# A change to a kernel

A Trainium2 kernel in Tile for eight cores. Each change is traced through the code before it is run; then its result is given, and at the end why.

## The inputs

From the reference program:

~~~python
D_MODEL = 2048
BATCH = 1
SEQ = 256
DEPTH = 1
MLA_HEADS = 8
MLA_Q_RANK = 512
MLA_KV_RANK = 256
MLA_NOPE_DIM = 128
MLA_ROPE_DIM = 64
MLA_V_DIM = 128
MLA_QK_DIM = MLA_NOPE_DIM + MLA_ROPE_DIM
MLA_Q_BLOCK = 128
MOBA_HEADS = 8
MOBA_HEAD_DIM = 128
MOBA_BLOCK = 256
MOBA_TOPK = 3
MOBA_Q_CHUNK = 32
MLA_WIDTH = MLA_HEADS * MLA_V_DIM
MOBA_WIDTH = MOBA_HEADS * MOBA_HEAD_DIM
MIX_WIDTH = MLA_WIDTH + MOBA_WIDTH
IN_SPLITS = (MLA_Q_RANK, MLA_KV_RANK, MLA_ROPE_DIM, MOBA_WIDTH, MOBA_WIDTH, MOBA_WIDTH)
IN_PROJ_DIM = sum(IN_SPLITS)
FFN_DIM = 5632
ROPE_THETA = 10000.0
NORM_EPS = 1e-6
NEG_INF = -1e30
kernel_name = "hymba_mla_moba_macaron_block"
_drawn_inputs = setup_float32
def setup_float32(seed: int = 0) -> dict:
    key = jax.random.key(0)
    ks = jax.random.split(key, 24)
    def w(k, fan_in, fan_out):
        return jax.random.normal(k, (DEPTH, fan_in, fan_out), jnp.float32) * fan_in ** -0.5
    def g(k, n):
        return 1.0 + 0.02 * jax.random.normal(k, (DEPTH, n), jnp.float32)
    return {
        "x": jax.random.normal(ks[0], (BATCH, SEQ, D_MODEL), jnp.float32),
        "ffn1_pre_g": g(ks[1], D_MODEL),
        "ffn1_w_gate": w(ks[2], D_MODEL, FFN_DIM),
        "ffn1_w_up": w(ks[3], D_MODEL, FFN_DIM),
        "ffn1_w_down": w(ks[4], FFN_DIM, D_MODEL),
        "ffn1_post_g": g(ks[5], D_MODEL),
        "mix_pre_g": g(ks[6], D_MODEL),
        "w_in": w(ks[7], D_MODEL, IN_PROJ_DIM),
        "mla_q_norm_g": g(ks[8], MLA_Q_RANK),
        "mla_kv_norm_g": g(ks[9], MLA_KV_RANK),
        "mla_w_uq": w(ks[10], MLA_Q_RANK, MLA_HEADS * MLA_QK_DIM),
        "mla_w_ukv": w(ks[11], MLA_KV_RANK, MLA_HEADS * (MLA_NOPE_DIM + MLA_V_DIM)),
        "mla_out_g": g(ks[12], MLA_WIDTH),
        "moba_out_g": g(ks[13], MOBA_WIDTH),
        "w_out": w(ks[14], MIX_WIDTH, D_MODEL),
        "mix_post_g": g(ks[15], D_MODEL),
        "ffn2_pre_g": g(ks[16], D_MODEL),
        "ffn2_w_gate": w(ks[17], D_MODEL, FFN_DIM),
        "ffn2_w_up": w(ks[18], D_MODEL, FFN_DIM),
        "ffn2_w_down": w(ks[19], FFN_DIM, D_MODEL),
        "ffn2_post_g": g(ks[20], D_MODEL),
    }
def setup_float32(seed=0):
    import zlib
    import numpy as np
    out = dict(_drawn_inputs(seed))
    spreads = {}
    factors = {'ffn1_pre_g': 3.056,
     'ffn1_post_g': 4.423,
     'mla_q_norm_g': 6.387,
     'mla_kv_norm_g': 4.056,
     'mla_out_g': 22.667,
     'moba_out_g': 21.73,
     'mix_post_g': 10.629,
     'ffn2_pre_g': 19.875,
     'ffn2_post_g': 35.069}
    for name, (base, spread) in spreads.items():
        noise = np.random.default_rng([zlib.crc32(name.encode()), seed]).standard_normal(out[name].shape)
        drawn = base * np.exp(spread * noise) if base else spread * noise
        out[name] = __import__('jax').numpy.asarray(drawn.astype(out[name].dtype))
    for name, factor in factors.items():
        out[name] = (out[name] * factor).astype(out[name].dtype)
    return out
def setup_inputs():
    return {k: jnp.asarray(v).astype(jnp.bfloat16) for k, v in setup_float32(0).items()}
~~~

## The kernel

This version passes the check below. Parts that the changes do not touch are left out, as marked.

~~~python
import contextlib
import heapq
import numpy as np
import ml_dtypes
from concourse import mybir
import concourse.bass as bass
BF = mybir.dt.bfloat16
F16 = mybir.dt.float16
F32 = mybir.dt.float32
I32 = mybir.dt.int32
AF = mybir.ActivationFunctionType
ALU = mybir.AluOpType
AXC = ("core_a", "core_b", "hbm")
GROUP = [list(range(8))]
EPS = 1e-6
NEG = -1e30
CHUNKS = [(0, 256), (256, 256), (512, 192)]
def input_shard_spec():
    return {
        "ffn1_w_gate": (None, None, AXC),
        "ffn1_w_up": (None, None, AXC),
        "ffn1_w_down": (None, AXC, None),
# ... lines 23 to 31 left out
def _consts():
    ident = np.eye(128, dtype=np.float32)
    rot = np.zeros((128, 128), np.float32)
    for m in range(64):
        rot[m + 64, m] = -1.0
        rot[m, m + 64] = 1.0
    kst = np.zeros((128, 128), np.float32)
    for m in range(32):
        kst[m, m] = kst[m + 32, m + 32] = 1.0
        kst[m + 32, m + 64] = -1.0
        kst[m, m + 96] = 1.0
    mask = np.where(np.arange(128)[None, :] <= np.arange(128)[:, None], 0.0, NEG)
    dup = np.kron(np.ones((2, 2)), np.eye(64))
    cb = np.concatenate([ident, rot, kst, mask, dup], axis=1).astype(ml_dtypes.bfloat16)
    def tables(dim):
        inv = (1.0 / (10000.0 ** (np.arange(0, dim, 2, dtype=np.float32) / dim))).astype(np.float32)
        ang = np.arange(256, dtype=np.float32)[None, :] * inv[:, None]
        c = np.concatenate([np.cos(ang), np.cos(ang)], axis=0)
        s = np.concatenate([np.sin(ang), np.sin(ang)], axis=0)
        return c, s
    blk = np.kron(np.eye(16), np.ones((8, 8))) / 4096.0
    m16 = np.kron(np.eye(16), np.ones((8, 1)))
    c1, s1 = tables(128)
    c2, s2 = tables(64)
    cf = np.concatenate([c1, s1, blk, m16, np.concatenate([c2, s2], axis=0)], axis=1)
    return cb, cf.astype(np.float32)
class _Sched:
    def __init__(self):
        self.free = {"P": 0.0, "V": 0.0, "A": 0.0}
        self.ev, self.blocked, self.heap, self.n = {}, {}, [], 0
    def spawn(self, gen, t, bias=0.0):
        heapq.heappush(self.heap, (t + bias, self.n, t, bias, gen))
        self.n += 1
    def signal(self, key, t):
        self.ev[key] = t
        for g, t0, bias in self.blocked.pop(key, []):
            self.spawn(g, max(t, t0), bias)
    def run(self):
        while self.heap:
            _, _, t, bias, g = heapq.heappop(self.heap)
            self.now = t
            while True:
                try:
                    k, v, *w = g.send(None)
# ... lines 76 to 80 left out
                if k == "E":
                    if v in self.ev:
                        if self.ev[v] <= t:
                            continue
                        t = self.ev[v]
                    else:
                        self.blocked.setdefault(v, []).append((g, t, bias))
                        break
                elif k == "T":
# ... lines 90 to 99 left out
def kernel(tc, ins, outs):
# ... lines 101 to 105 left out
    E = mybir.EngineType
    with contextlib.ExitStack() as st:
        st.enter_context(tc.manual_schedule(engines={E.PE, E.Activation, E.DVE, E.Pool, E.SP}))
        wp = st.enter_context(tc.sbuf_pool(name="w", bufs=1))
        ap = st.enter_context(tc.sbuf_pool(name="a", bufs=2))
        pp = st.enter_context(tc.psum_pool(name="ps", bufs=5))
        def big(h, name):
            return pp.tile([128, 512], F32, name=f"{name}_{h}", tag="big", bufs=4)
        def T(h, shape, dt, name, tag, bufs):
            return ap.tile(shape, dt, name=f"{name}_{h}", tag=f"{tag}_{h}", bufs=bufs)
        def misc(h, shape, dt, name):
            return pp.tile(shape, dt, name=f"{name}_{h}", tag=f"misc_{h}", bufs=2)
        chain = []
        def load(out, in_, ahead=6):
            i = nc.sync.dma_start(out=out, in_=in_)
            if len(chain) >= ahead:
                tc.add_manual_dep(
                    i.ins, chain[-ahead].ins.name,
                    mybir.DependencyInfo(mybir.DependencyClass.Sync, mybir.DependencyReason.DATA),
                    reason="dma throttle")
            chain.append(i)
            return i
        S1 = [wp.tile([128, 1040], F32, name=f"S1_{h}") for h in range(2)]
        S2 = [wp.tile([128, 1152], F32, name=f"S2_{h}") for h in range(2)]
        CT = [wp.tile([128, 8, 128], F16, name=f"CT_{h}") for h in range(2)]
        YR = [wp.tile([128, 256], F16, name=f"YR_{h}") for h in range(2)]
# ... lines 132 to 134 left out
        RV = [b16(S1[h]).rearrange("p (r f) -> p r f", r=8) for h in range(2)]
        HT32 = [S1[h][:].rearrange("p (r f) -> p r f", r=8) for h in range(2)]
        HT = [S1[h][:].bitcast(F16).rearrange("p (r f) -> p r f", r=8) for h in range(2)]
# ... lines 138 to 140 left out
        OG = [b16(S2[h]).rearrange("p (r f) -> p r f", r=8) for h in range(2)]
        cb = wp.tile([128, 640], BF, name="cb")
        ident, rot, kst, mask, dup = (cb[:, i * 128:(i + 1) * 128] for i in range(5))
        grow = wp.tile([16, 128], BF, name="grow")
        grow2 = wp.tile([8, 128], BF, name="grow2")
# ... lines 146 to 149 left out
        def ffn_weights(n):
            gs, us, ds = [], [], []
            for k in range(16):
                gs.append(wp.tile([128, 704], BF, name=f"g{n}_{k}", tag="wgu", bufs=37))
                us.append(wp.tile([128, 704], BF, name=f"u{n}_{k}", tag="wgu", bufs=37))
            for k in range(12):
                ds.append(dz[k // 6] if k % 6 == 5 else wp.tile([128, 1024], BF, name=f"d{n}_{k}", tag="wd", bufs=16))
            return gs, us, ds
        dz = [wp.tile([128, 1024], BF, name=f"dz{i}") for i in range(2)]
# ... lines 159 to 162 left out
        def load_gu(n, W, k, ahead=6):
            rows = slice(k * 128, (k + 1) * 128)
            load(W[0][k][:], ins[f"ffn{n}_w_gate"][0, rows, :], ahead)
            load(W[1][k][:], ins[f"ffn{n}_w_up"][0, rows, :], ahead)
        def load_d(n, W, i, ahead=6):
            j, k = divmod(i, 6)
            r = 128 if k < 5 else 64
            load(W[2][i][0:r, :], ins[f"ffn{n}_w_down"][0, k * 128:k * 128 + r, j * 1024:(j + 1) * 1024], ahead)
# ... lines 171 to 177 left out
        LATE, SMALL = 3, 6
        load(cb[:, 128:640], cb_d[:, 128:640], SMALL)
        cf = wp.tile([128, 912], F32, name="cf")
        load(cf[:], cf_d[:, :], SMALL)
        cosT, sinT, blk, m16, cmT = cf[:, 0:256], cf[:, 256:512], cf[:, 512:640], cf[:, 640:656], cf[:, 656:912]
        xr = []
        for h in range(2):
            t = wp.tile([128, 256], BF, name=f"xr{h}")
# ... lines 186 to 188 left out
        for nm in ("ffn1_post_g", "mix_pre_g", "mix_post_g", "ffn2_pre_g", "ffn2_post_g"):
            t = wp.tile([128, 256], BF, name="gv_" + nm)
            load(t[:], ins[nm][0, :].rearrange("(q f) -> q f", f=256).unsqueeze(0).to_broadcast([16, 8, 256]), SMALL)
            gvec[nm] = t
        load(grow2[0:4, :], ins["mla_q_norm_g"][0, :].rearrange("(k p) -> k p", p=128), SMALL)
        load(grow2[4:6, :], ins["mla_kv_norm_g"][0, :].rearrange("(k p) -> k p", p=128), SMALL)
        load(grow2[6:7, :], ins["mla_out_g"][0:1, :], SMALL)
        load(grow2[7:8, :], ins["moba_out_g"][0:1, :], SMALL)
        w_uq = wp.tile([128, 4, 192], BF, name="w_uq")
        load(w_uq[:], ins["mla_w_uq"][0].rearrange("(k p) f -> p k f", p=128), SMALL)
        w_ukv = wp.tile([128, 2, 256], BF, name="w_ukv")
        load(w_ukv[:], ins["mla_w_ukv"][0].rearrange("(k p) f -> p k f", p=128), SMALL)
        w_lat = wp.tile([128, 16, 128], BF, name="w_lat")
        w_q = wp.tile([128, 16, 128], BF, name="w_q")
        w_k = wp.tile([128, 16, 128], BF, name="w_k")
        w_v = wp.tile([128, 16, 128], BF, name="w_v")
# ... lines 205 to 207 left out
        w_o = wp.tile([128, 16, 256], BF, name="w_o")
        for i in range(4):
            load(w_o[:, i * 4:(i + 1) * 4, :], ins["w_out"][0, i * 512:(i + 1) * 512, :].rearrange("(k p) f -> p k f", p=128), LATE)
        for k in range(16):
            load_gu(2, W2, k, LATE)
        for i in range(12):
            if i % 6 < 5:
                load_d(2, W2, i, LATE)
        S = _Sched()
        P = lambda d, l=0.2: ("P", d, l)
        V = lambda d, l=0.13: ("V", d, l)
        A = lambda d, l=0.13: ("A", d, l)
        X = lambda d: ("X", d)
        mm = nc.tensor.matmul
        dve = nc.vector
        ident16 = wp.tile([128, 128], F16, name="ident16")
        ones = wp.tile([128, 1], BF, name="ones")
        dve.memset(ones[:], 1.0)
        ones_q = wp.tile([128, 1], BF, name="ones_q")
        dve.memset(ones_q[:], 0.5 / 512)
        ones_kv = wp.tile([128, 1], BF, name="ones_kv")
        dve.memset(ones_kv[:], 0.5 / 256)
        ones_d = wp.tile([128, 1], F32, name="ones_d")
        dve.memset(ones_d[:], 0.5 / 2048)
        epscol = wp.tile([128, 1], F32, name="epscol")
        dve.memset(epscol[:], 256 * EPS)
        onecol = wp.tile([128, 1], F32, name="onecol")
        dve.memset(onecol[:], 256.0)
        us2 = [wp.tile([128, 144], F32, name=f"us2_{h}") for h in range(2)]
        for h in range(2):
            dve.memset(us2[h][:], 0.0)
        hb3 = [wp.tile([128, 256], BF, name=f"hb3_{h}") for h in range(2)]
        for h in range(2):
            dve.memset(hb3[h][:], 0.0)
        gT = wp.tile([128, 24], F32, name="gT")
        w_uqs = wp.tile([128, 4, 256], F16, name="w_uqs")
        w_ukvs = wp.tile([128, 2, 256], F16, name="w_ukvs")
        gh = {nm: wp.tile([128, 256], F32, name="gh_" + nm) for nm in ("ffn1_post_g", "ffn2_post_g", "G2")}
        kT_n = wp.tile([128, 256], F16, name="kT_n")
        kT_p = wp.tile([128, 256], F16, name="kT_p")
        v_a = wp.tile([128, 2, 128], F16, name="v_a")
        kT_m = wp.tile([128, 256], F16, name="kT_m")
        v_m = wp.tile([128, 2, 128], F16, name="v_m")
        X1 = [wp.tile([128, 256], F32, name=f"x1_{h}") for h in range(2)]
        X2 = [wp.tile([128, 256], F32, name=f"x2_{h}") for h in range(2)]
        X1G = [wp.tile([128, 256], F32, name=f"x1g_{h}") for h in range(2)]
        SC = [wp.tile([128, 2], F32, name=f"sc_{h}") for h in range(2)]
        part = [wp.tile([128, 2048], BF, name=f"part_{h}") for h in range(2)]
        hTt = [wp.tile([128, 6, 128], BF, name=f"hT_{h}") for h in range(2)]
        R2 = [wp.tile([128, 2], F32, name=f"r2_{h}") for h in range(2)]
        def rsqrt2x(h, pairs):
            tmp = [T(h, [128, 1], F32, "nwt", "nwt", 4) for _ in pairs]
            for y, xh in pairs:
                dve.tensor_scalar(y.bitcast(I32), xh.bitcast(I32), -0.5, float(0x5F3759DF - 0x400000), ALU.mult, ALU.add)
            for _ in range(2):
                for (y, xh), a in zip(pairs, tmp):
                    dve.scalar_tensor_tensor(a[:], y, xh, y, ALU.mult, ALU.mult)
                for (y, xh), a in zip(pairs, tmp):
                    dve.scalar_tensor_tensor(y, a[:], 1.5, y, ALU.subtract, ALU.mult)
            return V(1.05)
        cc_box = []
        def send(h, key, out, in_, lat, **kw):
            cc, sems = cc_box
            sem = sems[key]
            inc = cc.remote_dma_broadcast_einops(out, in_, remote_sem=sem, **kw)
            cc.wait_inc(sem, inc, acquire=[out])
            S.signal(("sent", key), S.now)
            return X(lat)
        def gu_mm(ps, lhs, W, c, k):
            c0, cw = CHUNKS[c]
            mm(ps[:, 0:cw], lhsT=lhs, rhs=W[0][k][:, c0:c0 + cw], start=(k == 0), stop=False)
            mm(ps[:, 256:256 + cw], lhsT=lhs, rhs=W[1][k][:, c0:c0 + cw], start=False, stop=(k == 15))
            return P(2 * cw / 1950, 0.0)
        def silu(h, n, c, ps, r=None):
            c0, cw = CHUNKS[c]
            th = T(h, [128, 256], F32, "th", "th", 2)
            if r is not None:
                yield ("E", ("r2", h))
            nc.scalar.activation(th[:, 0:cw], ps[:, 0:cw], AF.Tanh, scale=0.5 if r is None else r[:, 0:1])
            yield A(0.27)
            dve.scalar_tensor_tensor(th[:, 0:cw], th[:, 0:cw], 1.0, ps[:, 0:cw], ALU.add, ALU.mult)
            yield V(0.4, 0.0)
            hb = hb3[h] if c == 2 else T(h, [128, 256], BF, "hb", "hb", 2)
            dve.scalar_tensor_tensor(hb[:, 0:cw], th[:, 0:cw], 0.5 if r is None else r[:, 1:2], ps[:, 256:256 + cw], ALU.mult, ALU.mult)
            yield V(0.4)
            tp = misc(h, [128, 256], BF, "tp")
            nc.tensor.transpose(tp[:, 0:128], hb[:, 0:128], ident)
            nc.tensor.transpose(tp[:, 128:256], hb[:, 128:256], ident)
            yield P(0.14)
            nc.scalar.copy(hTt[h][:, 2 * c:2 * c + 2, :], tp[:].rearrange("p (k t) -> p k t", t=128))
            yield A(0.27)
            yield ("S", ("hT", n, h, c))
        def dn_evac(h, n, j, ps):
            if j % 2 == 0:
                nc.scalar.copy(part[h][:, j * 512:(j + 1) * 512], ps[:])
                yield A(0.48)
            else:
                dve.tensor_copy(part[h][:, j * 512:(j + 1) * 512], ps[:])
                yield V(0.6)
            yield ("S", ("dn", n, h, j))
        def gu(h, n, c, lhs, W, r=None, arr=None):
            ps = big(h, "gu")
            for k in range(16):
                if arr:
                    yield ("T", arr(k))
                yield gu_mm(ps, lhs(k), W, c, k)
            S.spawn(silu(h, n, c, ps, r), S.now + 0.3)
        def dn(h, n, W, arr=None):
            ps = {}
            def part_mm(j, k):
                if arr:
                    yield ("T", arr(j // 2 * 6 + k))
                mm(ps[j][:], lhsT=hTt[h][:, k, :], rhs=W[2][j // 2 * 6 + k][:, j % 2 * 512:(j % 2 + 1) * 512], start=(k == 0), stop=(k == 5))
                yield P(0.263, 0.0)
                if k == 5:
                    S.spawn(dn_evac(h, n, j, ps[j]), S.now + 0.45)
            for c in range(2):
                yield ("E", ("hT", n, h, c))
            for j in range(3):
                ps[j] = big(h, "dn")
                for k in range(4):
                    yield from part_mm(j, k)
            yield ("E", ("hT", n, h, 2))
            for j in range(3):
                for k in range(4, 6):
                    yield from part_mm(j, k)
            ps[3] = big(h, "dn")
            for k in range(6):
                yield from part_mm(3, k)
        xT = [part[h][:].bitcast(F16).rearrange("p (k t) -> p k t", k=16) for h in range(2)]
        def consts():
            yield ("T", 12.4)
            dve.tensor_copy(ident16[:], ident)
            yield V(0.2)
            yield ("T", 13.2)
            gps = misc(0, [128, 16], BF, "gps")
            nc.tensor.transpose(gps[:], grow[:], ident[0:16, 0:16])
            yield P(0.1)
            dve.tensor_copy(gT[:, 0:16], gps[:])
            yield V(0.1)
            yield ("S", "gT")
        def prep(h, t0):
            yield ("T", t0)
            x, jk = xin[h], b16(S2[h])
            ss = T(h, [128, 4], F32, "ss1", "ss1", 1)
            nc.scalar.activation(jk[:, 0:1024], x[:, 0:1024], AF.Square, accum_out=ss[:, 0:1])
            dve.scalar_tensor_tensor(jk[:, 1024:1664], x[:, 1024:1664], 1.0, x[:, 1024:1664], ALU.mult, ALU.mult, accum_out=ss[:, 1:2])
            nc.scalar.activation(jk[:, 1664:2048], x[:, 1664:2048], AF.Square, accum_out=ss[:, 2:3])
            yield V(0.9)
            ms = T(h, [128, 1], F32, "ms", "ms", 2)
            dve.tensor_scalar(ss[:, 3:4], ss[:, 0:1], ss[:, 1:2], ss[:, 2:3], ALU.add, ALU.add)
            yield V(0.1)
            dve.tensor_scalar(ms[:], ss[:, 3:4], 0.5 / 2048, EPS / 2, ALU.mult, ALU.add)
            yield V(0.1)
            rr = T(h, [128, 1], F32, "ms", "ms", 2)
            yield rsqrt2x(h, [(rr[:], ms[:])])
            yield ("E", "gT")
            dg = T(h, [128, 128], F16, "dg", "dg", 1)
            dve.tensor_scalar(dg[:], ident16[:], rr[:], None, ALU.mult)
            yield V(0.15)
            for i in range(4):
                tp = misc(h, [128, 4, 128], F32, "xtp")
                for k in range(4):
                    kk = i * 4 + k
                    mm(tp[:, k, :], lhsT=x[:, kk * 128:(kk + 1) * 128], rhs=dg[:], start=True, stop=True)
                yield P(0.35)
                nd = 2 if i % 2 == 0 else 1
                k0 = i * 4
                dve.tensor_tensor(xT[h][:, k0:k0 + nd, :], tp[:, 0:nd, :], gT[:, k0:k0 + nd].unsqueeze(2).to_broadcast([128, nd, 128]), ALU.mult)
                for k in range(nd, 4):
                    nc.scalar.activation(xT[h][:, k0 + k, :], tp[:, k, :], AF.Copy, scale=gT[:, k0 + k:k0 + k + 1])
                S.free["V"] = max(S.free["V"], S.now) + 0.15 * nd + 0.05
                yield A(0.25 * (4 - nd))
                yield ("S", ("x", h, i))
            yield ("S", ("prep", h))
        def arr_gu1(k):
            return 14.8 + 1.09 * k + (1.6 if k >= 3 else 0)
        def arr_dn1(i):
            return 32.8 + 0.8 * (i + 1)
        def ffn1():
            lhs = [lambda k: xT[0][:, k, :], lambda k: xT[1][:, k, :]]
            ps = [big(0, "gu"), big(0, "gu"), big(0, "gu"), big(1, "gu")]
            LAG = 8
# ... lines 391 to 402 left out
            S.spawn(silu(1, 1, 0, ps[3]), S.now + 0.3)
            yield from dn(0, 1, W1, arr_dn1)
            yield from gu(1, 1, 1, lhs[1], W1)
            yield from gu(1, 1, 2, lhs[1], W1)
            yield from dn(1, 1, W1)
            for i in (5, 11):
                load_d(2, W2, i, LATE)
        def late_consts():
            yield ("E", "open")
            yield ("T", 45.2)
            for nm in ("ffn1_post_g", "ffn2_post_g"):
                dve.tensor_scalar(gh[nm][:], gvec[nm][:], 0.5, None, ALU.mult)
                yield V(0.2)
            dve.tensor_tensor(gh["G2"][:], gvec["mix_post_g"][:], gvec["ffn2_pre_g"][:], ALU.mult)
            yield V(0.3)
            for h in range(2):
                j = T(h, [128, 256], F32, "junk", "junk", 2)
                ss = T(h, [128, 1], F32, "ss", "ss", 2)
                nc.scalar.activation(j[:], xr[h][:], AF.Square, accum_out=ss[:])
                yield A(0.4)
                ps = misc(h, [128, 1], F32, "ssp")
                mm(ps[:], lhsT=blk, rhs=onecol[:], start=True, stop=False)
                mm(ps[:], lhsT=blk, rhs=ss[:], start=False, stop=True)
                yield P(0.1)
                yield rsqrt2x(h, [(SC[h][:, 0:1], ps[:])])
                dve.tensor_scalar(SC[h][:, 1:2], SC[h][:, 0:1], SC[h][:, 0:1], 256 * EPS, ALU.mult, ALU.mult)
                yield V(0.1)
            yield ("E", ("sent", "U10"))
            gps = misc(1, [128, 8], BF, "gps2")
            nc.tensor.transpose(gps[:], grow2[:], ident[0:8, 0:8])
            yield P(0.1)
            dve.tensor_copy(gT[:, 16:24], gps[:])
            yield V(0.1)
# ... lines 436 to 439 left out
            dve.tensor_copy(w_uqs[:, :, 224:256], w_uqs[:, :, 128:160])
            yield V(0.2, 0.0)
            for i in range(2):
                dve.tensor_scalar(w_ukvs[:, i, :], w_ukv[:, i, :], gT[:, 20 + i:21 + i], None, ALU.mult)
                yield V(0.2, 0.0)
        def stats(h, src):
            ps = misc(h, [128, 1], F32, "ssp")
            mm(ps[:], lhsT=blk, rhs=epscol[:], start=True, stop=False)
            j = T(h, [128, 256], F32, "junk", "junk", 2)
            ss = T(h, [128, 1], F32, "ss", "ss", 2)
            nc.scalar.activation(j[:], src, AF.Square, accum_out=ss[:])
            yield A(0.4)
            mm(ps[:], lhsT=blk, rhs=ss[:], start=False, stop=True)
            yield P(0.1)
            r = T(h, [128, 1], F32, "rr", "rr", 2)
            yield rsqrt2x(h, [(r[:], ps[:])])
            return r
        def reduce_parts(h, n):
            yield ("E", ("dn", n, h, 2))
            yield ("E", ("dn", n, h, 3))
            yield send(h, f"rv{n}{h}", RV[h], part[h][:], 3.3, rearrange="R (S a) (q f) -> S (a q) R f", sizes=dict(q=8))
            ps = misc(h, [128, 256], F32, "rs")
            for r in range(8):
                mm(ps[:], lhsT=ident, rhs=RV[h][:, r, :], start=(r == 0), stop=(r == 7))
            yield P(1.2)
            return ps
        def shard_to_cols(h, u, us):
            tp = misc(h, [128, 256], F16, "utp")
            for j in range(2):
                nc.tensor.transpose(tp[:, j * 128:(j + 1) * 128], u[:, j * 128:(j + 1) * 128], ident16[:])
            yield P(0.15)
            dve.tensor_copy(us.rearrange("p a (q j) -> p j a q", j=2), tp[:].rearrange("p (j a q) -> p j a q", j=2, q=8))
            yield V(0.35)
        def middle(h):
            rs = yield from reduce_parts(h, 1)
            hg = T(h, [128, 256], F32, "hg", "hg", 2)
            g = stats(h, rs[:])
            yield next(g)
            dve.tensor_tensor(hg[:], rs[:], gh["ffn1_post_g"][:], ALU.mult)
            r = yield from g
            x1 = X1[h]
            dve.scalar_tensor_tensor(x1[:], hg[:], r[:], xr[h][:], ALU.mult, ALU.add)
            yield V(0.4)
            g = stats(h, x1[:])
            yield next(g)
            xg = T(h, [128, 256], F32, "hg", "hg", 2)
            dve.tensor_tensor(xg[:], x1[:], gvec["mix_pre_g"][:], ALU.mult)
            r = yield from g
            u = T(h, [128, 256], F16, "u", "u", 1)
            dve.tensor_scalar(u[:], xg[:], r[:], None, ALU.mult)
# ... lines 490 to 498 left out
        def u1(h):
            Uk = U1[h].rearrange("p r (a k) -> p (r a) k", k=16)
            return lambda k: Uk[:, :, k]
        send32 = [wp.tile([128, 130], F32, name=f"send_{h}") for h in range(2)]
        def softmax_pv(h, ps, scale, v, col, gcol, tg):
            nk = 128 * (h + 1)
            snd = send32[h][:].bitcast(F16)
            mx = T(h, [128, 1], F32, "mx", "mx" + tg, 1)
            dve.reduce_max(mx[:], ps[:, 0:nk], axis=mybir.AxisListType.X)
            yield V(0.2 + 0.13 * h)
            nm = T(h, [128, 1], F32, "nm", "nm" + tg, 1)
            dve.tensor_scalar(nm[:], mx[:], scale, -1.0, ALU.mult, ALU.mult)
            yield V(0.07)
            p = T(h, [128, 256], F16, "p", "p" + tg, 1)
            rs = T(h, [128, 1], F32, "rs", "rs" + tg, 1)
            nc.scalar.activation(p[:, 0:nk], ps[:, 0:nk], AF.Exp, bias=nm[:], scale=scale, accum_out=rs[:])
            yield A(0.3 + 0.13 * h)
            ri = T(h, [128, 1], F32, "ri", "ri" + tg, 1)
            dve.reciprocal(ri[:], rs[:])
            yield V(0.07)
            dgi = T(h, [128, 128], F16, "dgi", "dgi" + tg, 1)
            dve.tensor_scalar(dgi[:], ident16[:], ri[:], None, ALU.mult)
            yield V(0.15)
            tp = misc(h, [128, 256], F32, "ptp")
            for b in range(h + 1):
                mm(tp[:, b * 128:(b + 1) * 128], lhsT=p[:, b * 128:(b + 1) * 128], rhs=dgi[:], start=True, stop=True)
            yield P(0.07 * (h + 1))
            pT = T(h, [128, 256], F16, "pT", "pT" + tg, 1)
            dve.tensor_copy(pT[:, 0:nk], tp[:, 0:nk])
            yield V(0.2 + 0.13 * h)
            o = misc(h, [128, 128], F32, "o")
            for b in range(h + 1):
                mm(o[:], lhsT=v[:, b, :], rhs=pT[:, b * 128:(b + 1) * 128], start=(b == 0), stop=(b == h))
            yield P(0.07 * (h + 1))
            sq = T(h, [128, 128], BF, "sq", "sq" + tg, 1)
            nc.scalar.activation(sq[:], o[:], AF.Square)
            dve.tensor_scalar(snd[:, col * 128:(col + 1) * 128], o[:], gT[:, gcol:gcol + 1], None, ALU.mult)
            yield V(0.2)
            s2 = misc(h, [128, 1], F32, "s2")
            mm(s2[:], lhsT=sq[:], rhs=ones[:], start=True, stop=True)
            yield P(0.07)
            dve.tensor_copy(send32[h][:, 128 + col:129 + col], s2[:])
            yield V(0.07)
            yield ("S", ("head", h, col))
        def moba(h):
# ... lines 544 to 581 left out
            yield P(0.25 + 0.14 * h)
            yield from softmax_pv(h, sm, 128 ** -0.5, v_m, 1, 23, "m")
        def mla(h):
            ts = slice(h * 128, (h + 1) * 128)
            u = u1(h)
            lp = misc(h, [128, 128], F32, "lp")
            for k in range(16):
                mm(lp[:], lhsT=w_lat[:, k, :], rhs=u(k), start=(k == 0), stop=(k == 15))
            yield P(1.15)
            yield ("S", ("lat", h))
            ls = T(h, [128, 128], F16, "ls", "ls", 1)
            nc.scalar.copy(ls[:], lp[:])
            yield A(0.2)
            C = CT[h]
# ... lines 596 to 603 left out
            yield P(0.26)
            st_ = misc(h, [128, 2], F32, "st")
            for i in range(2):
                mm(st_[:, 0:1], lhsT=sq[:, 4 + i, :], rhs=ones_kv[:], start=(i == 0), stop=(i == 1))
            kr = T(h, [128, 128], F16, "kr", "kr", 1)
            nc.scalar.copy(kr[:], kp[:, 0:128])
            yield P(0.1)
            pe = big(h, "pe")
            for i in range(4):
                mm(pe[:, 0:128], lhsT=w_uqs[:, i, 128:256], rhs=C[:, i, :], start=(i == 0), stop=(i == 3))
            mm(pe[:, 128:256], lhsT=kst, rhs=C[:, 6, :], start=True, stop=True)
            for i in range(4):
                mm(qp, lhsT=w_uqs[:, i, 0:128], rhs=C[:, i, :], start=(i == 0), stop=(i == 3))
            for i in range(4):
                mm(st_[:, 1:2], lhsT=sq[:, i, :], rhs=ones_q[:], start=(i == 0), stop=(i == 3))
            xh = T(h, [128, 2], F32, "xh", "xh", 1)
            rb = T(h, [128, 2], F32, "rb", "rb", 1)
            dve.tensor_scalar(xh[:], st_[:], EPS / 2, None, ALU.add)
            rsqrt2x(h, [(rb[:, i:i + 1], xh[:, i:i + 1]) for i in range(2)])
            yield V(1.45)
            dgk = T(h, [128, 128], F16, "dgk", "dgk", 1)
            dve.tensor_scalar(dgk[:], ident16[:], rb[:, 0:1], None, ALU.mult)
            yield V(0.15)
            mm(pe[:, 256:384], lhsT=kr[:], rhs=dgk[:], start=True, stop=True)
            tq = T(h, [128, 2, 128], F16, "tq", "tq", 1)
            dve.tensor_tensor(tq[:], pe[:, 0:256].rearrange("p (i t) -> p i t", i=2), cmT[:, ts].unsqueeze(1).to_broadcast([128, 2, 128]), ALU.mult)
            qn = T(h, [128, 128], F16, "qn", "qn", 1)
            nc.scalar.copy(qn[:], qp)
            yield V(0.35)
            mm(pe[:, 384:512], lhsT=dup, rhs=tq[:, 1, :], start=True, stop=True)
            nc.scalar.copy(kT_n[:, ts], pe[:, 256:384])
            yield P(0.07)
            nc.scalar.copy(kT_p[:, ts], pe[:, 384:512])
            nc.scalar.activation(v_a[:, h, :], kp[:, 128:256], AF.Copy, scale=rb[:, 0:1])
            yield A(0.2)
            sa = big(h, "sa")
            if h:
                mm(sa[:, 0:128], lhsT=qn[:], rhs=kT_n[:, 0:128], start=True, stop=False)
                mm(sa[:, 0:128], lhsT=tq[:, 0, :], rhs=kT_p[:, 0:128], start=False, stop=True)
            mm(sa[:, ts], lhsT=ident, rhs=mask, start=True, stop=False)
            mm(sa[:, ts], lhsT=qn[:], rhs=kT_n[:, ts], start=False, stop=False)
            mm(sa[:, ts], lhsT=tq[:, 0, :], rhs=kT_p[:, ts], start=False, stop=True)
            sc = T(h, [128, 1], F32, "sc", "scq", 1)
            dve.tensor_scalar(sc[:], rb[:, 1:2], 192 ** -0.5, None, ALU.mult)
            yield V(0.07)
            yield from softmax_pv(h, sa, sc[:], v_a, 0, 22, "a")
        def project(h):
            yield ("E", ("head", h, 0))
            yield ("E", ("head", h, 1))
            yield send(h, f"HT{h}", HT32[h], send32[h][:], 3.3, repeat="R p f -> S p R f")
            yp = big(h, "yp")
            for r in range(8):
                mm(yp[:, 256:512], lhsT=HT[h][:, r, 128:256], rhs=w_o[:, 8 + r, :], start=(r == 0), stop=(r == 7))
            rr = T(h, [128, 2], F32, "rr2", "rr2", 1)
            dve.reduce_sum(rr[:], HT32[h][:, :, 128:130].rearrange("p r c -> p c r"), axis=mybir.AxisListType.X)
            rh = T(h, [128, 2], F32, "rh", "rh", 1)
            dve.tensor_scalar(rh[:], rr[:], 0.5 / 1024, EPS / 2, ALU.mult, ALU.add)
            rsqrt2x(h, [(rr[:, i:i + 1], rh[:, i:i + 1]) for i in (1, 0)])
            yield P(1.1)
            for r in range(8):
                mm(yp[:, 0:256], lhsT=HT[h][:, r, 0:128], rhs=w_o[:, r, :], start=(r == 0), stop=(r == 7))
            yield P(0.6, 0.0)
            yt = T(h, [128, 256], F32, "yt", "hg", 2)
            nc.scalar.activation(yt[:], yp[:, 256:512], AF.Copy, scale=rr[:, 1:2])
            yield P(0.5)
            y = T(h, [128, 256], F16, "y", "u", 1)
            dve.scalar_tensor_tensor(y[:], yp[:, 0:256], rr[:, 0:1], yt[:], ALU.mult, ALU.add)
            yield V(0.4)
            yield send(h, f"YR{h}", YR[h][:], y[:], 2.2, rearrange="R (S a) f -> S (a R) f")
        def second_norm(h):
# ... lines 674 to 677 left out
            yield next(g)
            dve.scalar_tensor_tensor(ygs[:], yr[:], SC[h][:, 0:1], gh["G2"][:], ALU.mult, ALU.mult)
            nc.gpsimd.tensor_tensor(yg[:], yr[:], gvec["mix_post_g"][:], ALU.mult)
            r = yield from g
            u = T(h, [128, 256], F16, "u", "u", 1)
            dve.scalar_tensor_tensor(u[:], ygs[:], r[:], X1G[h][:], ALU.mult, ALU.add)
            yield V(0.4, 0.0)
            dve.scalar_tensor_tensor(X2[h][:], yg[:], r[:], X1[h][:], ALU.mult, ALU.add)
            us = us2[h]
            j = T(h, [128, 256], F32, "junk", "junk", 2)
            ss = T(h, [128, 1], F32, "ss", "ss", 2)
            nc.scalar.activation(j[:], X2[h][:], AF.Square, scale=SC[h][:, 0:1], accum_out=ss[:])
            yield from shard_to_cols(h, u[:], us[:].bitcast(F16).rearrange("p (a k) -> p a k", k=18)[:, :, 0:16])
            dve.tensor_scalar(us[:, 8:9], ss[:], SC[h][:, 1:2], None, ALU.add)
            yield V(0.15)
            yield send(h, f"U2{h}", U2f[h], us[:], 3.7, repeat="R p f -> S p R f")
            yield ("S", ("U2", h))
            M = T(h, [128, 8, 16], F32, "M", "M", 1)
            dve.tensor_tensor(M[:], U2f[h][:, :, 8].unsqueeze(2).to_broadcast([128, 8, 16]), m16.unsqueeze(1).to_broadcast([128, 8, 16]), ALU.mult)
            yield V(0.3)
            yield X(0.4)
            ps = misc(h, [128, 1], F32, "r2p")
            mm(ps[:], lhsT=M[:].rearrange("p r a -> p (r a)"), rhs=ones_d[:], start=True, stop=True)
            yield P(0.1)
            r = T(h, [128, 1], F32, "rr", "rr", 2)
            yield rsqrt2x(h, [(r[:], ps[:])])
            dve.tensor_scalar(R2[h][:, 0:1], r[:], 0.5, None, ALU.mult)
            dve.tensor_scalar(R2[h][:, 1:2], r[:], r[:], 0.5, ALU.mult, ALU.mult)
            yield V(0.2)
            yield ("S", ("r2", h))
        def u2(h):
            return lambda k: U2[h][:, :, k]
        def ffn2():
            yield ("E", ("U2", 0))
            for c in range(3):
                yield from gu(0, 2, c, u2(0), W2, R2[0])
            yield ("E", ("U2", 1))
            for c in range(3):
                yield from gu(1, 2, c, u2(1), W2, R2[1])
            yield from dn(0, 2, W2)
            yield from dn(1, 2, W2)
        def final(h):
            rs = yield from reduce_parts(h, 2)
            hg = T(h, [128, 256], F32, "hg", "hg", 2)
            g = stats(h, rs[:])
            yield next(g)
            dve.tensor_tensor(hg[:], rs[:], gh["ffn2_post_g"][:], ALU.mult)
            r = yield from g
            o = T(h, [128, 256], BF, "xo", "us", 1)
            dve.scalar_tensor_tensor(o[:], hg[:], r[:], X2[h][:], ALU.mult, ALU.add)
            yield V(0.4)
            yield send(h, f"OG{h}", OG[h], o[:], 2.5, repeat="R p f -> S p R f")
            nc.sync.dma_start(
                out=outs[0][0, h * 128:(h + 1) * 128, :].rearrange("(r a) (q f) -> (a q) r f", a=16, f=256),
                in_=OG[h])
        KEYS = [k + str(h) for h in range(2) for k in ("rv1", "U1", "CT", "HT", "YR", "U2", "rv2", "OG")]
        def opener():
            yield ("E", ("prep", 0))
            yield ("E", ("prep", 1))
            cc = st.enter_context(tc.collective(
                replica_groups=GROUP, sems=len(KEYS),
                shared_outs=[t[:] for t in (*S1, *S2, *CT, *YR)]))
            cc_box[:] = [cc, dict(zip(KEYS, cc.sems))]
            yield ("S", "open")
        for gen, bias in ((consts(), 0), (prep(0, 11.8), 0), (prep(1, 18.6), 0), (ffn1(), 0.1), (opener(), 0), (late_consts(), 0.3),
# ... lines 743 to 746 left out
~~~

## The check

Each version is built for the chip and then run in the instruction-level simulator with its race detector on. The run must end, and the outputs must be finite and agree with the reference within bounds. A version can fail by a data race, a semaphore race, a deadlock, NaN or inf, wrong values, a read of memory that it has not written, or a refusal by the build. The simulator fills memory that was never written with NaN and refuses most reads of bytes that still belong to an earlier tile. Tile gives a tile its slot at its first write; tiles of one tag take their slots in the order in which the code first writes them, while other ready work may be reordered; a deadlock over slots is found when the kernel is built.

## Change 1, to the kernel above

~~~diff
--- before.py
+++ after.py
@@ -1,5 +1,6 @@
 import contextlib
 import heapq
+import math
 import numpy as np
 import ml_dtypes
 from concourse import mybir
@@ -49,7 +50,7 @@
         c = np.concatenate([np.cos(ang), np.cos(ang)], axis=0)
         s = np.concatenate([np.sin(ang), np.sin(ang)], axis=0)
         return c, s
-    blk = np.kron(np.eye(16), np.ones((8, 8))) / 4096.0
+    blk = np.kron(np.eye(16), np.ones((8, 8))) / 2048.0
     m16 = np.kron(np.eye(16), np.ones((8, 1)))
     c1, s1 = tables(128)
     c2, s2 = tables(64)
@@ -214,6 +215,7 @@
             if i % 6 < 5:
                 load_d(2, W2, i, LATE)
         S = _Sched()
+        nc.scalar.preload_act_table_set("natural_log_exp_and_others")
         P = lambda d, l=0.2: ("P", d, l)
         V = lambda d, l=0.13: ("V", d, l)
         A = lambda d, l=0.13: ("A", d, l)
@@ -221,18 +223,18 @@
         mm = nc.tensor.matmul
         dve = nc.vector
         ident16 = wp.tile([128, 128], F16, name="ident16")
+        cvals = {}
+        for nm, val in (("eps", EPS), ("one", 1.0), ("c40", 40.0), ("s192", -0.5 * math.log(192.0)), ("e256", math.log(256 * EPS))):
+            cvals[nm] = wp.tile([128, 1], F32, name="cv_" + nm)
+            dve.memset(cvals[nm][:], val)
         ones = wp.tile([128, 1], BF, name="ones")
         dve.memset(ones[:], 1.0)
         ones_q = wp.tile([128, 1], BF, name="ones_q")
-        dve.memset(ones_q[:], 0.5 / 512)
+        dve.memset(ones_q[:], 1.0 / 512)
         ones_kv = wp.tile([128, 1], BF, name="ones_kv")
-        dve.memset(ones_kv[:], 0.5 / 256)
+        dve.memset(ones_kv[:], 1.0 / 256)
         ones_d = wp.tile([128, 1], F32, name="ones_d")
-        dve.memset(ones_d[:], 0.5 / 2048)
-        epscol = wp.tile([128, 1], F32, name="epscol")
-        dve.memset(epscol[:], 256 * EPS)
-        onecol = wp.tile([128, 1], F32, name="onecol")
-        dve.memset(onecol[:], 256.0)
+        dve.memset(ones_d[:], 1.0 / 2048)
         us2 = [wp.tile([128, 144], F32, name=f"us2_{h}") for h in range(2)]
         for h in range(2):
             dve.memset(us2[h][:], 0.0)
@@ -255,16 +257,15 @@
         part = [wp.tile([128, 2048], BF, name=f"part_{h}") for h in range(2)]
         hTt = [wp.tile([128, 6, 128], BF, name=f"hT_{h}") for h in range(2)]
         R2 = [wp.tile([128, 2], F32, name=f"r2_{h}") for h in range(2)]
-        def rsqrt2x(h, pairs):
-            tmp = [T(h, [128, 1], F32, "nwt", "nwt", 4) for _ in pairs]
-            for y, xh in pairs:
-                dve.tensor_scalar(y.bitcast(I32), xh.bitcast(I32), -0.5, float(0x5F3759DF - 0x400000), ALU.mult, ALU.add)
-            for _ in range(2):
-                for (y, xh), a in zip(pairs, tmp):
-                    dve.scalar_tensor_tensor(a[:], y, xh, y, ALU.mult, ALU.mult)
-                for (y, xh), a in zip(pairs, tmp):
-                    dve.scalar_tensor_tensor(y, a[:], 1.5, y, ALU.subtract, ALU.mult)
-            return V(1.05)
+        def rsqrt(h, out, src, scale=1.0, bias="eps", outs=()):
+            n = src.shape[1]
+            lg = T(h, [128, 2], F32, "lg", "lg", 3)
+            nc.scalar.activation(lg[:, 0:n], src, AF.Ln, bias=cvals[bias][:], scale=scale)
+            yield A(0.08, 0.17)
+            nc.scalar.activation(out, lg[:, 0:n], AF.Exp, scale=-0.5)
+            for o, c, pw, f in outs:
+                nc.scalar.activation(o, lg[:, c:c + 1], AF.Exp, scale=pw, bias=cvals[f][:] if f else 0.0)
+            yield A(0.08 * (1 + len(outs)), 0.17)
         cc_box = []
         def send(h, key, out, in_, lat, **kw):
             cc, sems = cc_box
@@ -280,22 +281,29 @@
             return P(2 * cw / 1950, 0.0)
         def silu(h, n, c, ps, r=None):
             c0, cw = CHUNKS[c]
-            th = T(h, [128, 256], F32, "th", "th", 2)
+            th = T(h, [128, 256], F32, "th", "th", 3)
             if r is not None:
                 yield ("E", ("r2", h))
-            nc.scalar.activation(th[:, 0:cw], ps[:, 0:cw], AF.Tanh, scale=0.5 if r is None else r[:, 0:1])
-            yield A(0.27)
-            dve.scalar_tensor_tensor(th[:, 0:cw], th[:, 0:cw], 1.0, ps[:, 0:cw], ALU.add, ALU.mult)
-            yield V(0.4, 0.0)
+            th = th[:, 0:cw]
+            nc.scalar.activation(th, ps[:, 0:cw], AF.Relu, bias=cvals["c40"][:], scale=1.0 if r is None else r[:, 0:1])
+            yield A(0.27, 0.05)
+            nc.scalar.activation(th, th, AF.Exp, bias=cvals["c40"][:], scale=-1.0)
+            yield A(0.31, 0.05)
+            nc.scalar.activation(th, th, AF.Ln, bias=cvals["one"][:])
+            yield A(0.31, 0.05)
+            nc.scalar.activation(th, th, AF.Exp, scale=-1.0)
+            yield A(0.31, 0.1)
+            dve.scalar_tensor_tensor(th, th, 1.0 if r is None else r[:, 1:2], ps[:, 0:cw], ALU.mult, ALU.mult)
+            yield V(0.4, 0.06)
             hb = hb3[h] if c == 2 else T(h, [128, 256], BF, "hb", "hb", 2)
-            dve.scalar_tensor_tensor(hb[:, 0:cw], th[:, 0:cw], 0.5 if r is None else r[:, 1:2], ps[:, 256:256 + cw], ALU.mult, ALU.mult)
-            yield V(0.4)
+            dve.tensor_tensor(hb[:, 0:cw], th, ps[:, 256:256 + cw], ALU.mult)
+            yield V(0.36)
             tp = misc(h, [128, 256], BF, "tp")
             nc.tensor.transpose(tp[:, 0:128], hb[:, 0:128], ident)
             nc.tensor.transpose(tp[:, 128:256], hb[:, 128:256], ident)
             yield P(0.14)
-            nc.scalar.copy(hTt[h][:, 2 * c:2 * c + 2, :], tp[:].rearrange("p (k t) -> p k t", t=128))
-            yield A(0.27)
+            dve.tensor_copy(hTt[h][:, 2 * c:2 * c + 2, :], tp[:].rearrange("p (k t) -> p k t", t=128))
+            yield V(0.33)
             yield ("S", ("hT", n, h, c))
         def dn_evac(h, n, j, ps):
             if j % 2 == 0:
@@ -354,13 +362,10 @@
             dve.scalar_tensor_tensor(jk[:, 1024:1664], x[:, 1024:1664], 1.0, x[:, 1024:1664], ALU.mult, ALU.mult, accum_out=ss[:, 1:2])
             nc.scalar.activation(jk[:, 1664:2048], x[:, 1664:2048], AF.Square, accum_out=ss[:, 2:3])
             yield V(0.9)
-            ms = T(h, [128, 1], F32, "ms", "ms", 2)
             dve.tensor_scalar(ss[:, 3:4], ss[:, 0:1], ss[:, 1:2], ss[:, 2:3], ALU.add, ALU.add)
-            yield V(0.1)
-            dve.tensor_scalar(ms[:], ss[:, 3:4], 0.5 / 2048, EPS / 2, ALU.mult, ALU.add)
-            yield V(0.1)
+            yield V(0.2)
             rr = T(h, [128, 1], F32, "ms", "ms", 2)
-            yield rsqrt2x(h, [(rr[:], ms[:])])
+            yield from rsqrt(h, rr[:], ss[:, 3:4], 1.0 / 2048)
             yield ("E", "gT")
             dg = T(h, [128, 128], F16, "dg", "dg", 1)
             dve.tensor_scalar(dg[:], ident16[:], rr[:], None, ALU.mult)
@@ -416,17 +421,14 @@
             dve.tensor_tensor(gh["G2"][:], gvec["mix_post_g"][:], gvec["ffn2_pre_g"][:], ALU.mult)
             yield V(0.3)
             for h in range(2):
-                j = T(h, [128, 256], F32, "junk", "junk", 2)
+                j = T(h, [128, 256], F32, "junk", "junk", 1)
                 ss = T(h, [128, 1], F32, "ss", "ss", 2)
                 nc.scalar.activation(j[:], xr[h][:], AF.Square, accum_out=ss[:])
                 yield A(0.4)
                 ps = misc(h, [128, 1], F32, "ssp")
-                mm(ps[:], lhsT=blk, rhs=onecol[:], start=True, stop=False)
-                mm(ps[:], lhsT=blk, rhs=ss[:], start=False, stop=True)
+                mm(ps[:], lhsT=blk, rhs=ss[:], start=True, stop=True)
                 yield P(0.1)
-                yield rsqrt2x(h, [(SC[h][:, 0:1], ps[:])])
-                dve.tensor_scalar(SC[h][:, 1:2], SC[h][:, 0:1], SC[h][:, 0:1], 256 * EPS, ALU.mult, ALU.mult)
-                yield V(0.1)
+                yield from rsqrt(h, SC[h][:, 0:1], ps[:], bias="one", outs=[(SC[h][:, 1:2], 0, -1.0, "e256")])
             yield ("E", ("sent", "U10"))
             gps = misc(1, [128, 8], BF, "gps2")
             nc.tensor.transpose(gps[:], grow2[:], ident[0:8, 0:8])
@@ -443,16 +445,15 @@
                 dve.tensor_scalar(w_ukvs[:, i, :], w_ukv[:, i, :], gT[:, 20 + i:21 + i], None, ALU.mult)
                 yield V(0.2, 0.0)
         def stats(h, src):
-            ps = misc(h, [128, 1], F32, "ssp")
-            mm(ps[:], lhsT=blk, rhs=epscol[:], start=True, stop=False)
-            j = T(h, [128, 256], F32, "junk", "junk", 2)
+            j = T(h, [128, 256], F32, "junk", "junk", 1)
             ss = T(h, [128, 1], F32, "ss", "ss", 2)
             nc.scalar.activation(j[:], src, AF.Square, accum_out=ss[:])
-            yield A(0.4)
-            mm(ps[:], lhsT=blk, rhs=ss[:], start=False, stop=True)
-            yield P(0.1)
+            yield A(0.4, 0.1)
+            ps = misc(h, [128, 1], F32, "ssp")
+            mm(ps[:], lhsT=blk, rhs=ss[:], start=True, stop=True)
+            yield P(0.05, 0.15)
             r = T(h, [128, 1], F32, "rr", "rr", 2)
-            yield rsqrt2x(h, [(r[:], ps[:])])
+            yield from rsqrt(h, r[:], ps[:])
             return r
         def reduce_parts(h, n):
             yield ("E", ("dn", n, h, 2))
@@ -616,11 +617,9 @@
                 mm(qp, lhsT=w_uqs[:, i, 0:128], rhs=C[:, i, :], start=(i == 0), stop=(i == 3))
             for i in range(4):
                 mm(st_[:, 1:2], lhsT=sq[:, i, :], rhs=ones_q[:], start=(i == 0), stop=(i == 3))
-            xh = T(h, [128, 2], F32, "xh", "xh", 1)
             rb = T(h, [128, 2], F32, "rb", "rb", 1)
-            dve.tensor_scalar(xh[:], st_[:], EPS / 2, None, ALU.add)
-            rsqrt2x(h, [(rb[:, i:i + 1], xh[:, i:i + 1]) for i in range(2)])
-            yield V(1.45)
+            sc = T(h, [128, 1], F32, "sc", "scq", 1)
+            yield from rsqrt(h, rb[:], st_[:], outs=[(sc[:], 1, -0.5, "s192")])
             dgk = T(h, [128, 128], F16, "dgk", "dgk", 1)
             dve.tensor_scalar(dgk[:], ident16[:], rb[:, 0:1], None, ALU.mult)
             yield V(0.15)
@@ -643,23 +642,20 @@
             mm(sa[:, ts], lhsT=ident, rhs=mask, start=True, stop=False)
             mm(sa[:, ts], lhsT=qn[:], rhs=kT_n[:, ts], start=False, stop=False)
             mm(sa[:, ts], lhsT=tq[:, 0, :], rhs=kT_p[:, ts], start=False, stop=True)
-            sc = T(h, [128, 1], F32, "sc", "scq", 1)
-            dve.tensor_scalar(sc[:], rb[:, 1:2], 192 ** -0.5, None, ALU.mult)
-            yield V(0.07)
+            yield P(0.25 + 0.14 * h)
             yield from softmax_pv(h, sa, sc[:], v_a, 0, 22, "a")
         def project(h):
             yield ("E", ("head", h, 0))
             yield ("E", ("head", h, 1))
             yield send(h, f"HT{h}", HT32[h], send32[h][:], 3.3, repeat="R p f -> S p R f")
             yp = big(h, "yp")
+            rr = T(h, [128, 2], F32, "rr2", "rr2", 1)
+            dve.reduce_sum(rr[:], HT32[h][:, :, 128:130].rearrange("p r c -> p c r"), axis=mybir.AxisListType.X)
             for r in range(8):
                 mm(yp[:, 256:512], lhsT=HT[h][:, r, 128:256], rhs=w_o[:, 8 + r, :], start=(r == 0), stop=(r == 7))
-            rr = T(h, [128, 2], F32, "rr2", "rr2", 1)
-            dve.reduce_sum(rr[:], HT32[h][:, :, 128:130].rearrange("p r c -> p c r"), axis=mybir.AxisListType.X)
-            rh = T(h, [128, 2], F32, "rh", "rh", 1)
-            dve.tensor_scalar(rh[:], rr[:], 0.5 / 1024, EPS / 2, ALU.mult, ALU.add)
-            rsqrt2x(h, [(rr[:, i:i + 1], rh[:, i:i + 1]) for i in (1, 0)])
-            yield P(1.1)
+            yield P(0.2, 0.05)
+            yield from rsqrt(h, rr[:], rr[:], 1.0 / 1024)
+            yield P(0.4)
             for r in range(8):
                 mm(yp[:, 0:256], lhsT=HT[h][:, r, 0:128], rhs=w_o[:, r, :], start=(r == 0), stop=(r == 7))
             yield P(0.6, 0.0)
@@ -684,7 +680,7 @@
             yield V(0.4, 0.0)
             dve.scalar_tensor_tensor(X2[h][:], yg[:], r[:], X1[h][:], ALU.mult, ALU.add)
             us = us2[h]
-            j = T(h, [128, 256], F32, "junk", "junk", 2)
+            j = T(h, [128, 256], F32, "junk", "junk", 1)
             ss = T(h, [128, 1], F32, "ss", "ss", 2)
             nc.scalar.activation(j[:], X2[h][:], AF.Square, scale=SC[h][:, 0:1], accum_out=ss[:])
             yield from shard_to_cols(h, u[:], us[:].bitcast(F16).rearrange("p (a k) -> p a k", k=18)[:, :, 0:16])
@@ -699,11 +695,12 @@
             ps = misc(h, [128, 1], F32, "r2p")
             mm(ps[:], lhsT=M[:].rearrange("p r a -> p (r a)"), rhs=ones_d[:], start=True, stop=True)
             yield P(0.1)
-            r = T(h, [128, 1], F32, "rr", "rr", 2)
-            yield rsqrt2x(h, [(r[:], ps[:])])
-            dve.tensor_scalar(R2[h][:, 0:1], r[:], 0.5, None, ALU.mult)
-            dve.tensor_scalar(R2[h][:, 1:2], r[:], r[:], 0.5, ALU.mult, ALU.mult)
-            yield V(0.2)
+            lg = T(h, [128, 2], F32, "lg", "lg", 3)
+            nc.scalar.activation(lg[:, 0:1], ps[:], AF.Ln)
+            yield A(0.08, 0.17)
+            nc.scalar.activation(R2[h][:, 0:1], lg[:, 0:1], AF.Exp, scale=-0.5)
+            nc.scalar.activation(R2[h][:, 1:2], lg[:, 0:1], AF.Exp, scale=-1.0)
+            yield A(0.16, 0.17)
             yield ("S", ("r2", h))
         def u2(h):
             return lambda k: U2[h][:, :, k]
~~~

### Trace

1. The hunks, in order.
 - `import math`; `blk` goes from /4096 to /2048, inside `cf`.
 - `preload_act_table_set("natural_log_exp_and_others")` is added.
 - Five `[128, 1]` F32 columns `cvals` (eps, one, c40, s192, e256) come in; `epscol` and `onecol` go; `ones_q`, `ones_kv` and `ones_d` double.
 - `rsqrt2x` (DVE, tag `nwt`) becomes the generator `rsqrt` (ACT Ln then Exp, tag `lg`, 3 slots per h).
 - `silu`: Tanh becomes Relu, Exp, Ln, Exp; tag `th` has 3 slots; the `hTt` copy moves from ACT to DVE.
 - `prep`: one `ms` tile goes.
 - `late_consts`: one matmul instead of two, and `SC` written by `rsqrt`; tag `junk` goes to 1.
 - `stats`: `ps` (tag `misc_h`) is taken after the Square, with one matmul.
 - `mla`: `rb` and `sc` come from `rsqrt`; `xh` goes.
 - `project`: `reduce_sum` moves above the first matmuls; `rh` goes.
 - `second_norm`: `junk` goes to 1; `R2` is written by Ln and two Exps.

2. Scales. Is every factor of two accounted for? In the old code `dve.tensor_scalar(ms[:], ss[:, 3:4], 0.5 / 2048, EPS / 2, ...)` feeds y(1.5 - xh·y·y), which gives 1/sqrt(2·xh); two sign flips cancel. So the old inputs were half the mean and the new ones must be the whole mean. `blk` sums 8 partitions of 256 elements, 2048 in all, and now divides by 2048. The old eps term was 8·256·EPS/4096 = EPS/2; now `bias="eps"` adds EPS inside Ln. The old `onecol` gave 8·256/4096 = 0.5; now bias "one" gives 1. `prep` has scale 1/2048, `project` 1/1024, `ones_q` 1/512, `ones_kv` 1/256. All agree.

3. Extra outputs. `outs=[(SC[h][:, 1:2], 0, -1.0, "e256")]` gives exp(-lg + ln(256·EPS)) = SC0²·256·EPS, the old product. `(sc[:], 1, -0.5, "s192")` gives exp(-0.5·lg1 - 0.5·ln 192), which is rb[:, 1]·192^-0.5. In `second_norm` the Ln has no eps, but `us[:, 8:9]` already holds `ss` plus `SC[:, 1:2]`, and the old path added none there either. The forms match.

4. `silu` values. Relu(r·x + 40), Exp(-t + 40) = e^-x for x above -40, Ln(e + 1), Exp(-l) = sigmoid. Could it reach inf? Relu floors t at 0, so Exp is at most e^40 = 2.4e17, finite, and Ln gives 40. Large positive x gives Exp near 0, Ln(1) = 0, sigmoid 1. At x = -100 the result is about 4e-18 instead of 0, which is harmless. The rounding of x + 40 in fp32 is about 4e-6, far below bf16. In ffn2 the old `R2[:, 0]` was 0.5r for tanh and `R2[:, 1]` 0.5r²; now they are r and r². Then th·r²·ps·up matches, and with r None th with the factor 1.0 replaces (tanh + 1)·0.5.

5. Operands. Reading PSUM from ACT (`ps[:]`, `st_[:]`) and from DVE (`tp`, bf16) is legal: the Trainium skill's PSUM page allows ScalarE and VectorE reads of any dtype at element alignment. In the new DVE product, `th` is in SBUF and `ps[:, 256:256 + cw]` is its only PSUM input; the stt likewise has one. Bias and scale columns are `[128, 1]` per partition. `src.shape[1]` is 1 or 2, and `lg[:, 0:n]` matches `rb[:]` and `rr[:]`. Every Ln input comes from a written tile.

6. Activation tables. Could Relu or Square be missing from the preloaded set? The Trainium skill's ScalarE page names `natural_log_exp_and_others` as holding both exp and ln, and says that cheap functions such as relu and copy are in every set. It also says a compiler pass puts a load before any activation that needs one. It does not describe `preload_act_table_set`, so that call's signature is a small remaining risk.

7. First writes. The `cvals` memsets are written before the generators start, so `cvals["eps"]` exists when `prep` reads it, and the five keys eps, one, c40, s192, e256 cover every name used. `sc` in `mla` is written by the third Exp inside `rsqrt` before `softmax_pv` reads it. In `project`, `reduce_sum` now reads `HT32` first, but `send` with `acquire=[out]` is still before it in the code, and PE's reads are tracked separately. `rr` is overwritten in place only after Ln has read it.

8. `junk` at 1 slot: is anything held? `j` is only ever the dump output of a Square, with no reader, so the next write needs only the earlier Square on the same ACT queue. `lg`: written at once, its readers follow on ACT; `mla`, `stats` and `second_norm` of one h do not nest inside each other's open `lg`, and even a fourth would wait only for Exps. No cycle follows from these.

9. `misc_h`, 2 banks. In `middle` and `final`, `rs` holds one slot. `g = stats(h, rs[:])`, `yield next(g)` issues the Square; `hg` on DVE follows; only then does `yield from g` write `ps`. Both readers of `rs` precede `ps` in code order, whereas before the eps matmul came earlier. The slot pressure falls.

10. `big`, 4 banks, with a slower `silu`. Its delays up to `hb` are now about 0.32 + 0.36 + 0.36 + 0.41 + 0.46 = 1.9 µs. Could PE block on a fifth `big` whose release sits behind a DVE copy of a later transpose? `gu` takes 16·0.26 = 4.2 µs, longer than one silu. `dn` starts after `("hT", n, h, 0)` and `("hT", n, h, 1)`, so two silus are complete; chunk 2's silu can still hold a bank while it takes its first three, in ffn1's first `dn` the h = 1 chunk 0 silu can hold another, and `ps[3]` is taken only after `("hT", n, h, 2)`. In ffn1's first `dn`, j = 2 starts no earlier than `arr_dn1(6)` = 38.4, and only after `("hT", 1, 0, 0)` and `("hT", 1, 0, 1)`. At ffn2's `dn(0)`, only silu(1, 2) is open. No cycle appears. Lines of `ffn1` are left out, so the initial spawns of the h = 0 silus cannot be timed.

11. `th` has 3 slots and h = 0 has up to three silus open at once in ffn1, one slot each; `hb` has 2, with chunk 2 on `hb3`. In ffn2 the `th` write comes after `("r2", h)`, and `R2` needs only `misc_h` and ACT, not `big`.

12. Space: +1 `th` and -1 `junk` per h cancel at 1 KiB each; `nwt`, `xh`, `rh`, `ms`, `epscol` and `onecol` outweigh `lg` and `cvals`. SBUF does not grow.

13. Weighing. Nothing found is a fault. The riskiest new access is the longer hold of `big` by `silu`, with its `hTt` copy now on DVE; `yield ("E", ("hT", n, h, c))` before `dn` takes its banks closes it in the printed lines. What remains is unseen scheduling and the preload call. The forecast is that the version passes.

Verdict before the run: it passes the check (chance of passing: 82 in 100).

### Result

The version passed the check.

## Why change 1 passed

A near version deadlocked:

~~~text
concourse.bass_interp.DeadlockException: Deadlock detected!
Tile th_0_619 (needed by I-620, InstActivation from kernel.py::288) is waiting for a slot of tag 'th_0' (without tag= or offset=, a tile's tag is its name) of pool 'a' (bufs=2); all of that tag's slots are held by th_0_615, th_0_617.
[cut]
~~~

From that version to this one:

~~~diff
--- before.py
+++ after.py
@@ -282,5 +282,5 @@
         def silu(h, n, c, ps, r=None):
             c0, cw = CHUNKS[c]
-            th = T(h, [128, 256], F32, "th", "th", 2)
+            th = T(h, [128, 256], F32, "th", "th", 3)
             if r is not None:
                 yield ("E", ("r2", h))
@@ -422,5 +422,5 @@
             yield V(0.3)
             for h in range(2):
-                j = T(h, [128, 256], F32, "junk", "junk", 2)
+                j = T(h, [128, 256], F32, "junk", "junk", 1)
                 ss = T(h, [128, 1], F32, "ss", "ss", 2)
                 nc.scalar.activation(j[:], xr[h][:], AF.Square, accum_out=ss[:])
@@ -446,5 +446,5 @@
                 yield V(0.2, 0.0)
         def stats(h, src):
-            j = T(h, [128, 256], F32, "junk", "junk", 2)
+            j = T(h, [128, 256], F32, "junk", "junk", 1)
             ss = T(h, [128, 1], F32, "ss", "ss", 2)
             nc.scalar.activation(j[:], src, AF.Square, accum_out=ss[:])
@@ -681,5 +681,5 @@
             dve.scalar_tensor_tensor(X2[h][:], yg[:], r[:], X1[h][:], ALU.mult, ALU.add)
             us = us2[h]
-            j = T(h, [128, 256], F32, "junk", "junk", 2)
+            j = T(h, [128, 256], F32, "junk", "junk", 1)
             ss = T(h, [128, 1], F32, "ss", "ss", 2)
             nc.scalar.activation(j[:], X2[h][:], AF.Square, scale=SC[h][:, 0:1], accum_out=ss[:])
~~~

The weakest place is tag `th` of one half in `silu`. Each call's tile is written by the Relu activation and read last by `dve.tensor_tensor(hb[:, 0:cw], th, ps[:, 256:256 + cw], ALU.mult)`. Between the two the change puts three more activations, each followed by a yield, so other generators' instructions, a further `silu` of the same half among them, can be emitted in between.

The near version had `T(h, [128, 256], F32, "th", "th", 2)`. Its message says `th_0_619`, needed by an activation, waits while `th_0_615` and `th_0_617` hold both slots: three tiles of half 0 open at once. The likely cycle: the third tile's Relu stands on ACT's in-order queue ahead of activations that the first two still need, so neither slot is released. Deciding rule, from the message and the manual schedule: where the accesses that release a tile stand behind the next first write on the same in-order queue, a tag needs as many slots as tiles can be open together in emitted order. With Tanh, only DVE touched `th` after its first write, so this cycle could not form at two slots.

With `"th", "th", 3` the third first write needs no release; each half has three chunks per FFN. The `junk` tag dropped from 2 to 1; its tile is only the dump of a Square and has no reader, so a later Square needs only the earlier one, also on ACT. The values hold because `blk`, `ones_q`, `ones_kv` and `ones_d` double with the eps terms.

On a chip. No chip run of this version is shown, and a pass in the simulator leaves that open.

The trace in hindsight. Step 11 decided it: "h = 0 has up to three silus open at once in ffn1, one slot each". The near message shows exactly that count, with two slots.

Step 13 is false in "The riskiest new access is the longer hold of `big` by `silu`": the shown deadlock is over `th_0`, not `big`. Step 8 is false in "even a fourth would wait only for Exps" as a reason for safety: those Exps are on ACT too, and if they stood behind the fourth Ln the wait would be the same kind of cycle as on `th`. Step 7 is false in "the third Exp inside `rsqrt`": `sc` is written by the second Exp, which is the third activation after the Ln and the first Exp. Step 11 is false in "`R2` needs only `misc_h` and ACT": its path also has the DVE product `M` and a PE matmul. Step 12 wrongly counts `ms` as space freed: `rr` in `prep` still takes tag `ms` with 2 slots.

Step 10 named left-out `ffn1` lines. The pass settles the doubt about the `preload_act_table_set` call for the build and simulator only.

To carry over. When a change puts more yields between a tile's first write and its last read in hand-interleaved generators, count how many tiles of that tag can be open together in emitted order, and compare with `bufs`.
